# A change to a kernel

A Trainium2 kernel in raw Bass. Each change is traced through the code before it is run; then its result is given, and at the end why.

## The inputs

From the reference program:

~~~python
D_MODEL = 2048
BATCH = 1
SEQ = 128
DEPTH = 2
DEC_BATCH = 1
DEC_SEQ = 128
PAST_LEN = 128
GRID_W = 64
N_MIXERS = 2
N_HEADS = 16
HEAD_DIM = D_MODEL // N_HEADS
NA_ROWS_MAX = 8
NA_COLS = 16
RPB_R = 2 * NA_ROWS_MAX - 1
RPB_C = 2 * NA_COLS - 1
S5_CH = 16
S5_GROUPS = D_MODEL // S5_CH
S5_P = 64
Q_BLOCK = 128
EPS = 1e-6
DT_MIN = 0.001
DT_MAX = 0.1
kernel_name = "hybrid_na_s5_prefix_denoise_step"
_drawn_inputs = setup_inputs
def setup_inputs(seed: int = 0) -> dict:
    key = jax.random.key(seed)
    ks = jax.random.split(key, 32)
    f32 = jnp.float32
    d = D_MODEL
    sd = d ** -0.5
    def nrm(k, shape, s=1.0):
        return jax.random.normal(k, shape, f32) * s
    n_idx = jnp.arange(S5_P, dtype=f32)
    return {
        "x_prompt": nrm(ks[0], (BATCH, SEQ, d)),
        "x_sample": nrm(ks[1], (DEC_BATCH, DEC_SEQ, d)),
        "cache_l0_k": nrm(ks[2], (DEC_BATCH, PAST_LEN, N_HEADS, HEAD_DIM)),
        "cache_l0_v": nrm(ks[3], (DEC_BATCH, PAST_LEN, N_HEADS, HEAD_DIM)),
        "state_l1_s5": nrm(ks[4], (DEC_BATCH, 2, 2, S5_GROUPS, S5_P), 0.5),
        "c": nrm(ks[5], (DEC_BATCH, d)),
        "c_ctx": nrm(ks[6], (d,)),
        "l0_norm_g": 1.0 + nrm(ks[7], (d,), 0.1),
        "l0_w_ada": nrm(ks[8], (d, 3 * d), 0.5 * sd),
        "l0_b_ada": nrm(ks[9], (3 * d,), 0.01),
        "l0_w_in": nrm(ks[10], (d, 4 * d), sd),
        "l0_rpb": nrm(ks[11], (N_HEADS, RPB_R, RPB_C), 0.1),
        "l0_w_out": nrm(ks[12], (d, d), sd),
        "l1_norm_g": 1.0 + nrm(ks[13], (d,), 0.1),
        "l1_w_ada": nrm(ks[14], (d, 3 * d), 0.5 * sd),
        "l1_b_ada": nrm(ks[15], (3 * d,), 0.01),
        "l1_w_in": nrm(ks[16], (d, 2 * d), sd),
        "l1_a_re": -0.5 + nrm(ks[17], (2, S5_GROUPS, S5_P), 0.01),
        "l1_a_im": jnp.pi * n_idx + nrm(ks[18], (2, S5_GROUPS, S5_P), 0.01),
        "l1_log_dt": jax.random.uniform(ks[19], (2, S5_GROUPS), f32,
                                        minval=math.log(DT_MIN), maxval=math.log(DT_MAX)),
        "l1_b_re": nrm(ks[20], (2, S5_GROUPS, S5_P, S5_CH), (2.0 * S5_CH) ** -0.5),
        "l1_b_im": nrm(ks[21], (2, S5_GROUPS, S5_P, S5_CH), (2.0 * S5_CH) ** -0.5),
        "l1_c_re": nrm(ks[22], (2, S5_GROUPS, S5_CH, S5_P), (2.0 * S5_P) ** -0.5),
        "l1_c_im": nrm(ks[23], (2, S5_GROUPS, S5_CH, S5_P), (2.0 * S5_P) ** -0.5),
        "l1_d": nrm(ks[24], (d,)),
        "l1_w_glu": nrm(ks[25], (d, d), sd),
        "l1_b_glu": nrm(ks[26], (d,), 0.01),
        "l1_w_out": nrm(ks[27], (d, d), sd),
        "final_norm_g": 1.0 + nrm(ks[28], (d,), 0.1),
    }
def setup_inputs(seed=0):
    import zlib
    import numpy as np
    out = dict(_drawn_inputs(seed))
    spreads = {}
    factors = {'cache_l0_k': 2.937,
     'l0_b_ada': 4.257,
     'l0_rpb': 64.0,
     'l1_b_ada': 3.047,
     'l1_a_re': 20.615,
     'l1_b_glu': 64.0,
     'l1_c_re': 3.219,
     'l1_c_im': 3.234}
    for name, (base, spread) in spreads.items():
        noise = np.random.default_rng([zlib.crc32(name.encode()), seed]).standard_normal(out[name].shape)
        drawn = base * np.exp(spread * noise) if base else spread * noise
        out[name] = __import__('jax').numpy.asarray(drawn.astype(out[name].dtype))
    for name, factor in factors.items():
        out[name] = (out[name] * factor).astype(out[name].dtype)
    return out
~~~

## The kernel

This version passes the check below. Parts that the changes do not touch are left out, as marked.

~~~python
import math
from contextlib import ExitStack
import concourse.bass as bass
from concourse import mybir
import numpy as np
F32 = mybir.dt.float32
F32R = mybir.dt.float32r
ALU = mybir.AluOpType
ACT = mybir.ActivationFunctionType
AX = mybir.AxisListType.X
P = 128
D = 2048
KT = D // P
NS = 2
BN = 512
CK = 4
# ... lines 17 to 20 left out
QSCALE = float(P) ** -0.5
# ... lines 22 to 27 left out
NW = 4
# ... lines 29 to 31 left out
NQ = 4 * NW
GQ = 2 * NR // 4
B_IN0, B_OUT0, B_IN1, B_GLU, B_OUT1, B_END = 0, 16, 20, 28, 32, 36
# ... lines 35 to 41 stand in the diff
TG = KT // 2
# ... lines 43 to 61 stand in the diff
TICK, TICKS2, PER_UNIT = 1.11, 1.85, 2.8
def scan_plan():
    sums, starts, ends, ticks = [U_AT[0] + 2, U_AT[1] + 2, None, None], [None] * NW, [None] * NW, {}
    done, room = [0] * NW, 0.0
    for k in range(sums[0], UB * B_END):
        room = min(room + PER_UNIT, 2 * PER_UNIT)
        while True:
            due = [w for w in range(NW) if sums[w] is not None and k >= sums[w] + 4 and done[w] < NCH]
# ... lines 70 to 93 left out
def place(k):
    if k < T_IN0 * UB:
        return k % T_IN0, k // T_IN0
    j = k - UB * B_TURNS
    if 0 <= j < 3 * UB:
        return B_TURNS + j // 2 % 3, 2 * (j // 6) + j % 2
# ... lines 100 to 111 stand in the diff
    return next(((w, k - x) for w, x in enumerate(starts) if 0 <= k - x < n), None)
def quarters_at(starts, k):
    return [(w, q) for w, x in enumerate(starts) for q in range(4) if x + (q // 2 if w == NW - 1 else q) == k]
def outputs_at(k):
    return [(w, k - x) for w, x in enumerate(Y_AT) if 0 <= k - x < 4]
def ahead(k):
    return [(i, g) for i, units in enumerate(X_AT) for g, x in enumerate(units) if x == k]
# ... lines 119 to 137 stand in the diff
    return sum(x <= b for x in FIN_B)
def ada_order(b):
    return sum(ada_beside(x) for x in range(b))
def build(nc, d):
    with ExitStack() as ctx:
        K = 1024
# ... lines 144 to 150 left out
        araw = at("araw", [P, 2, CK * BN], 64 * K)
# ... lines 152 to 156 left out
        WA = at("WA", [P, NS, D], 144 * K)
        m = 160 * K
        const = at("const", [P, 2 * P + 2 * KT], m)
        ident = const[:, 0:P]
# ... lines 161 to 170 left out
        adasb = at("adasb", [P, 2, BN], m + 10 * K)
# ... lines 172 to 174 left out
        qkvz = at("qkvz", [P, 4, NS, BN], 112 * K)
        qT = at("qT", [P, NS, BN], ar)
        kT = at("kT", [P, NS, BN], ar + 4 * K)
        pr = at("pr", [P, 3, BN], ar + 8 * K)
        pT = at("pT", [P, 3, BN], ar)
# ... lines 180 to 216 left out
        ps = ctx.enter_context(nc.psum_tensor("ps", [P, 8, BN], F32))
        band_d = nc.dram_tensor("band_scratch", (NW, 4, 4, 2, S5C, NDL * S5C), F32).ap()
# ... lines 219 to 228 left out
        s_araw = [sem(f"araw_in{i}") for i in range(2)]
        s_hi, s_lo, s_wused = sem("w_hi"), sem("w_lo"), sem("w_used")
        s_ada0, s_ada1 = sem("ada_early_used"), sem("ada_used")
        s_cz, s_cond, s_adasb = sem("cond_zero"), sem("cond_ready"), sem("ada_sb")
        s_adaE, s_adaEout = sem("ada_early_fin"), sem("ada_early_out")
        s_adafin, s_adaout, s_bg = sem("ada_fin"), sem("ada_out"), sem("bgate_in")
        s_growout, s_gatein = sem("gate_rows_stored"), sem("gate_in")
        s_evA, s_evV = sem("acc_evacuated_act"), sem("acc_evacuated_dve")
        s_tp, s_taff, s_xhi, s_xlo = sem("t_pe"), sem("t_affine"), sem("x_hi"), sem("x_lo")
        s_dve, s_pool = sem("dve_order"), sem("pool_order")
        s_ang, s_exp, s_pow = sem("s5_angles"), sem("s5_exp"), sem("s5_powers")
        s_pwb, s_pwc = sem("b_powers"), sem("c_powers")
        s_btm, s_btT, s_bs = sem("b_table"), sem("b_tr"), sem("b_staged")
# ... lines 242 to 244 left out
        s_band, s_bandsb, s_bandd, s_bandout = sem("band_pe"), sem("band_sb"), sem("band_d"), sem("band_stored")
        s_attin, s_kvout = sem("att_in"), sem("kv_out")
        s_qT, s_qTsb, s_kT, s_kTsb = sem("qT_pe"), sem("qT_sb"), sem("kT_pe"), sem("kT_sb")
        s_sc, s_sub, s_prob = sem("scores"), sem("scores_shifted"), sem("probs")
        s_pT, s_pTsb, s_pv, s_og = sem("pT_pe"), sem("pT_sb"), sem("pv"), sem("gated_o")
# ... lines 250 to 273 left out
        def wait_evacuated(eng, b):
            if b < B_OUT0:
                eng.wait_ge(s_evA, NS * (b + 1))
            elif b < B_IN1:
                eng.wait_ge(s_evV, NS * (b - B_OUT0 + 1))
            elif b < B_GLU:
                eng.wait_ge(s_evA, NS * (B_OUT0 + b - B_IN1 + 1))
            else:
                eng.wait_ge(s_evV, NS * (B_IN1 - B_OUT0 + b - B_GLU + 1))
# ... lines 283 to 296 left out
        def _(sp):
# ... lines 298 to 309 left out
            def store_u(w):
                for st in range(NS):
                    sp.wait_ge(s_evA, NS * (B_OUT0 + w) + st + 1)
                    sp.dma_start(u_d[st * P:(st + 1) * P, w * BN:(w + 1) * BN], ub[w % 2][:, st]).then_inc(s_ubout[w % 2], 16)
            def load_u(w):
                sp.wait_ge(s_ubout[w % 2], 32 * (w // 2 + 1))
                if w == 0:
                    sp.wait_ge(s_adaout, GATE1 + 1)
                else:
                    sp.wait_ge(s_u2p, 2 * w)
# ... lines 320 to 324 left out
            for g in range(B_END * NCK):
# ... lines 326 to 328 left out
                for e in [2 * p + i for p in pairs_at(g) for i in range(2)]:
                    if e >= E_SLOTS:
                        sp.wait_ge(s_ada0, e - E_SLOTS + 1)
                    dst, landed = early_slot(e)
                    sp.dma_start(dst, d["wada"][e // NCK, :, e % NCK]).then_inc(landed, 16)
                if g >= 4:
                    sp.wait_ge(s_wused, 2 * (g - 3))
                slot = w_slot(g)[0]
                sp.dma_start(raw[:, slot], d["w"][g]).then_inc(s_raw[slot], 16)
                for w in range(NW):
                    if g == NCK * (B_IN1 + w + 1) + 3:
# ... lines 340 to 355 stand in the diff
            sp.wait_ge(s_fin, 2)
            sp.dma_start(d["y"][1, :, 0:2 * BN], X[:, 1, 0:2 * BN]).then_inc(s_out, 16)
            sp.wait_ge(s_out, 48)
        @block.gpsimd
        def _(pool):
# ... lines 361 to 407 left out
            def store_bands(w):
                pool.wait_ge(s_bandd, 4 * (w + 1))
# ... lines 410 to 416 left out
            def gate_rows(lay):
                pool.wait_ge(s_adaout, (GATE0, GATE1)[lay] + 1)
# ... lines 419 to 430 left out
            for hb in range(NH // HB):
                if hb >= 1:
                    pool.wait_ge(s_pv, hb)
# ... lines 434 to 440 stand in the diff
                    gate_bias(1)
                    gate_load(0)
                quarter(3 * hb + 1)
                pool.wait_ge(s_evA, NS * (4 * hb + 2))
                pool.dma_start(d["new_k"][:, hb * BN:(hb + 1) * BN], qkvz[:, 1, 0]).then_inc(s_kvout, 16)
                quarter(3 * hb + 2)
                pool.wait_ge(s_evA, NS * (4 * hb + 3))
                pool.dma_start(d["new_v"][:, hb * BN:(hb + 1) * BN], qkvz[:, 2, 0]).then_inc(s_kvout, 16)
# ... lines 449 to 456 left out
            for half in range(2):
                pool.wait_ge(s_bsout[half], 16 * NQ)
# ... lines 459 to 543 left out
        def _(pe):
            mm = nc.tensor.matmul
            tr = nc.tensor.transpose
# ... lines 547 to 552 left out
            def ada_early(p):
                for e in (2 * p, 2 * p + 1):
# ... lines 555 to 560 stand in the diff
                        kt = e % NCK * CK + i
                        for j in range(4):
                            c0 = i * BN + j * P
                            last = mm(ps[32 * j:32 * j + 32, 4, 0:P], cT32[:, kt], src[:, c0:c0 + P],
# ... lines 565 to 583 stand in the diff
                                    pe.wait_ge(s_qTsb, 2 * (n // 3 + 1))
                                if n < 12 and n % 3 == 2:
# ... lines 586 to 593 stand in the diff
                                    src = bt[:, ri, 4 * half + 2 * r:4 * half + 2 * r + 2].rearrange("p e c -> p (e c)")
                                    last = tr(ps[:, table_bank(n, half), c0:c0 + P], src, ident[:])
                            last.then_inc(s_btT, 1)
# ... lines 597 to 605 stand in the diff
                            for ri in range(2):
                                for j in range(4):
                                    lhs = (bbf, bbb)[half][:, ri, 2 * j:2 * j + 2].rearrange("p e c -> p (e c)")
                                    j0 = (0, 2)[half]
                                    rhs = ce[:, ri, j0:j0 + CH].rearrange("p s (j e) c -> p e s j c", e=2)[:, :, :, j]
                                    out = ps[32 * j:32 * j + 32, table_bank(n, 0), half * P:(half + 1) * P]
# ... lines 612 to 614 left out
            def transposed(i, g):
                n = TG * i + g
                src = (WA, WA, WA, Y, WA)[i]
                if i == 0:
                    pe.wait_ge(s_xn, g // 2 + 1)
                if i == 1:
                    pe.wait_ge(s_og, 2 * (g // 2 + 1) if g < 4 else 8)
                    if g == 0:
                        pe.wait_ge(s_adasb, EARLY + 2)
                if i == 2:
                    pe.wait_ge((s_xnv, s_xn)[g // 2 % 2], (1, 5)[g // 2 % 2] + g // 4)
                if i == 3:
                    pe.wait_ge(s_yin[g // 2], 16)
                    if g == 0:
                        pe.wait_ge(s_uTsb, 2 * NW)
                        pe.wait_ge(s_Ssb, 4 * 4 * NW)
                if i == 4:
                    pe.wait_ge(s_g, 2 * (g // 2 + 1))
# ... lines 633 to 638 stand in the diff
                    for st in range(NS):
                        last = tr(ps[:, x_bank(n), (2 * k + st) * P:(2 * k + st + 1) * P],
                                  src[:, st, (2 * g + k) * P:(2 * g + k + 1) * P], ident[:])
                last.then_inc(s_tp, 1)
            def unit(k0, b, u):
                if b in STAGES:
# ... lines 645 to 652 stand in the diff
                    last = products(k0, b, u, (1,))
                else:
                    last = products(k0, b, u, range(NS))
                last.then_inc(s_wused, 1)
# ... lines 657 to 666 left out
            def last_block(b):
                wait_evacuated(pe, b - 2)
                for st in range(NS):
                    for u in range(UB):
                        if st == 0:
                            pe.wait_ge(s_lo, UB * b + u + 1)
                        last = products(UB * b + u, b, u, (st,))
                    last.then_inc(s_last, 1)
            def q_or_k(src, dst_bank, s):
                for st in range(NS):
# ... lines 677 to 720 stand in the diff
                        c = slice(h * P, (h + 1) * P)
                        mm(ps[:, 5, c], pT[:, 0, c], qkvz[:, 2, 0, c], start=True, stop=True)
                        mm(ps[:, 6, c], pT[:, 1, c], qkvz[:, 2, 1, c], start=True, stop=False)
# ... lines 724 to 738 stand in the diff
                            pe.wait_ge(s_adasb, EARLY + n // KT - 1)
                        pe.wait_ge(s_araw[n % 2], 16 * ((N_EARLY + E_SLOTS - 1) // E_SLOTS + n // 2 + 1))
                        ada_tile(n % KT, araw[:, n % 2]).then_inc(s_ada1, 1)
            def s5_transposed(w):
                pe.wait_ge(s_u2p, 2 * (w + 1))
                if w == 0:
                    pe.wait_ge(s_adaout, fins(B_END))
# ... lines 746 to 803 left out
            ada_early(1)
            pe.wait_ge(s_const, 16)
            transposed(0, 0)
            early_columns(0)
            for k in range(NU - UB):
                b, u = place(k)
                if u == 0 and b == B_IN1:
                    pe.wait_ge(s_bandd, NQ)
# ... lines 812 to 825 stand in the diff
            last_block(B_END - 1)
        @block.scalar
        def _(act):
            af = nc.scalar.activation
# ... lines 830 to 832 left out
            af(cT32[:, :, 0:NS], condT[:], ACT.Silu).then_inc(s_cond, 1)
# ... lines 834 to 845 left out
            def root(i):
                act.wait_ge(s_rstd, 2 * i + 1)
                af(stat[:, 8 * i + 4:8 * i + 6], stat[:, 8 * i + 2:8 * i + 4], ACT.Sqrt).then_inc(s_stat, 1)
                act.wait_ge(s_rstd, 2 * i + 2)
            def scale_rows(i, src, dst, blocks):
                for c in blocks:
                    cols = slice(c * BN, (c + 1) * BN)
                    for st in range(NS):
                        last = af(dst[:, st, cols], src[:, st, cols], ACT.Copy, scale=stat[:, 8 * i + 6 + st:8 * i + 7 + st])
                    last.then_inc(s_xn, 1)
            def poles():
                act.wait_ge(s_pole, 16 * 3)
                af(tmp[:, 3], tmp[:, 0], ACT.Exp).then_inc(s_exp, 1)
            def pole_angles():
                act.wait_ge(s_ang, 1)
                af(tmp[:, 5], tmp[:, 4], ACT.Exp)
                af(tmp[:, 9], tmp[:, 8], ACT.Sin)
                af(tmp[:, 10], tmp[:, 8], ACT.Sin, scale=0.5).then_inc(s_mag, 1)
            def adasb_early(c):
                act.wait_ge(s_ada0, NCK * (c + 1))
                if c >= 2:
                    act.wait_ge(s_adaE, c - 1)
                af(adasb[:, c % 2, 0:P], ps[:, 4, 0:P], ACT.Copy).then_inc(s_adasb, 1)
            def tables(k):
# ... lines 870 to 876 stand in the diff
                            af(bs[:, half].rearrange("p x c -> p (x c)"), ps[:, table_bank(n, half)], ACT.Copy).then_inc(s_bs, 1)
                            c0 = (n % 4 * 2 + half) * BN
                            act.wait_ge(s_bs, 2 * n + half + 1)
                            act.dma_start(bt_d[n // 4, :, c0:c0 + BN], bs[:, half].rearrange("p x c -> p (x c)")).then_inc(s_bsout[half], 16)
                    if k == units[3]:
# ... lines 882 to 886 left out
                        af(bands[:, n % 4, :, 0:CH - 1], bank[:, P:2 * P].rearrange("p (e k c) -> p e k c", e=2, c=S5C)[
                            :, :, 0:CH - 1], ACT.Copy).then_inc(s_bandsb, 1)
# ... lines 889 to 895 left out
            def split(k):
                g = k // 2
                slot, loads = w_slot(g)
                act.wait_ge(s_raw[slot], 16 * loads)
                last = NU - UB
                if 4 <= k < last:
                    act.wait_ge(s_wused, k - 3)
                if k >= last + 4:
                    act.wait_ge(s_wused, k - 7)
                src = raw[:, slot, (k % 2) * 2 * BN:(k % 2 + 1) * 2 * BN]
                af(whi_at(k).rearrange("p k c -> p (k c)"), src, ACT.Copy).then_inc(s_hi, 1)
            def high(i, g):
                n = TG * i + g
                act.wait_ge(s_tp, n + 1)
                done = TG // 2 * (i // 2) + g // 2 + 1
                if i in (0, 2) and g % 2 == 0:
                    act.wait_ge(s_taff, done)
                elif i in (0, 2):
                    if i == 0:
                        act.wait_ge(s_adaEout, g + 1)
                    if i == 2 and g == 1:
                        act.wait_ge(s_adaout, SCALE1 + 1)
                    for k in range(2):
                        for st in range(NS):
                            kt = 2 * g + k
                            x = ps[:, x_bank(n), (2 * k + st) * P:(2 * k + st + 1) * P]
                            last = af(x, x, ACT.Identity, bias=shT[:, i // 2, kt, st:st + 1],
                                      scale=gsT[:, i // 2, kt, st:st + 1])
                    last.then_inc(s_tact, 1)
                    act.wait_ge(s_tact, done)
                af(xhi[:, 2 * g:2 * g + 2].rearrange("p k s c -> p (k s c)"), ps[:, x_bank(n)], ACT.Copy).then_inc(s_xhi, 1)
            def evacuate_in0(b):
                hb, j = b // 4, b % 4
                if hb >= 1:
                    if j == 0:
                        act.wait_ge(s_qT, hb)
                    elif j == 1:
                        act.wait_ge(s_kT, hb)
                        act.wait_ge(s_kvout, 32 * hb)
                    elif j == 2:
                        act.wait_ge(s_pv, hb)
                        act.wait_ge(s_kvout, 32 * hb)
                    else:
# ... lines 939 to 961 stand in the diff
                    for i in range(3):
                        af(pT[:, i], ps[:, 5 + i], ACT.Copy).then_inc(s_pTsb, 1)
            def s5_ordered(w):
# ... lines 965 to 969 left out
                for e in range(2):
                    dst = u2p[:].rearrange("p v (e t c) -> p v e t c", e=2, t=CH)[:, :, e]
                    af(dst, u2[:, :, e].rearrange("p t (v c) -> p v t c", c=S5C), ACT.Copy).then_inc(s_u2p, 1)
            def s5_transposed(w, i):
                act.wait_ge(s_uT, 2 * w + i + 1)
                dst = utf[:, w].rearrange("p (g v) m -> p v g m", g=2)[:, 4 * i:4 * i + 4]
                af(dst, ps[:, 5 + i].rearrange("p (v g m) -> p v g m", v=4, g=2), ACT.Copy).then_inc(s_uTsb, 1)
# ... lines 977 to 1007 left out
            def s5_outputs(w, q):
# ... lines 1009 to 1014 left out
                af(dst, bank.rearrange("p (r t c) -> p t r c", r=4, t=CH), ACT.Gelu_apprx_tanh).then_inc(s_ysb, 1)
# ... lines 1016 to 1022 left out
            def s5_beside(k):
# ... lines 1024 to 1034 left out
                if k == Y_AT[NW - 1] + 4:
                    act.wait_ge(s_fsT, 1)
                    act.wait_ge(s_y, 4 * NW)
                    af(fso[:].rearrange("p i c -> p (i c)"), ps[:, 6, 0:2 * P], ACT.Copy).then_inc(s_fso, 1)
# ... lines 1039 to 1045 stand in the diff
                b, u = place(k)
# ... lines 1047 to 1053 stand in the diff
                    act.wait_ge(s_ada1, KT * fins(b))
# ... lines 1055 to 1070 stand in the diff
                    if b < B_GLU and not B_OUT0 <= b < B_IN1:
                        act.wait_ge(s_wused, k + 1)
                    if b < B_OUT0:
                        evacuate_in0(b)
                    if B_IN1 <= b < B_IN1 + NW:
                        w = b - B_IN1
                        if w >= 2:
                            act.wait_ge(s_ubout[w % 2], 32 * (w // 2))
                        for st in range(NS):
                            af(ub[w % 2][:, st], ps[:, acc_bank(b) + st], ACT.Copy).then_inc(s_evA, 1)
# ... lines 1081 to 1083 left out
                    if B_IN1 + NW <= b < B_GLU:
                        c0 = (b - B_IN1 - NW) * BN
                        for st in range(NS):
                            af(WA[:, st, c0:c0 + BN], ps[:, acc_bank(b) + st], ACT.Silu).then_inc(s_evA, 1)
# ... lines 1088 to 1123 left out
        def _(dve):
# ... lines 1125 to 1226 left out
            def add_diagonals(n):
# ... lines 1228 to 1232 left out
                tt(diag, diag, dm[:, n % 4], ALU.add).then_inc(s_bandd, 1)
            def tables(k):
                for n in range(NQ):
                    units = table_units(n)
                    if k == units[0]:
                        b_bar(n)
                    for ri in range(2):
                        if k == units[0] + 1 + ri:
                            b_table(n, ri)
                        if k == units[2] + ri:
                            c_table(n, ri)
                    if k == units[4]:
# ... lines 1245 to 1251 stand in the diff
                t = modt[:, 0:2 * NS].rearrange("p (k s) -> p k s", s=NS)
                seq(tt(t, val[:, 2:4], bias[1], ALU.add))
                gain = gT[:, 0, kts].unsqueeze(2).to_broadcast([P, 2, NS])
                nc.vector.scalar_tensor_tensor(gsT[:, 0, kts], t, 1.0, gain, ALU.add, ALU.mult).then_inc(s_adaEout, 1)
                dve.wait_ge(s_adaEout, c + 1)
            def split(k):
                g = k // 2
                slot = w_slot(g)[0]
                dve.wait_ge(s_hi, k + 1)
                src = raw[:, slot, (k % 2) * 2 * BN:(k % 2 + 1) * 2 * BN]
                tt(wlo[:, slot, k % 2].rearrange("p k c -> p (k c)"), src,
                   whi_at(k).rearrange("p k c -> p (k c)").bitcast(F32), ALU.subtract).then_inc(s_lo, 1)
# ... lines 1264 to 1273 left out
            def low(i, g):
                n = TG * i + g
                dve.wait_ge(s_xhi, n + 1)
                tt(xlo[:, 2 * g:2 * g + 2].rearrange("p k s c -> p (k s c)"), ps[:, x_bank(n)],
                   xhi[:, 2 * g:2 * g + 2].rearrange("p k s c -> p (k s c)").bitcast(F32), ALU.subtract).then_inc(s_xlo, 1)
            def by_head(x):
# ... lines 1280 to 1287 stand in the diff
                    tr_ = nc.vector.tensor_reduce
                    tr_(asm[:, 0], by_head(ps[:, 5]), AX, ALU.max)
                    seq(tr_(asm[:, 2], by_head(ps[:, 7]), AX, ALU.max))
                    tt(by_head(pr[:, 0]), by_head(ps[:, 5]), over_keys(asm[:, 0]), ALU.subtract).then_inc(s_sub, 1)
                    seq(tt(pr[:, 1], ps[:, 6], bias_b[:], ALU.add))
                    seq(tr_(asm[:, 1], by_head(pr[:, 1]), AX, ALU.max))
# ... lines 1294 to 1314 stand in the diff
            def modulation(b, u):
                if u == 1 and b in (FIN_B[GATE0], FIN_B[GATE1]):
                    lay = (FIN_B[GATE0], FIN_B[GATE1]).index(b)
# ... lines 1318 to 1324 stand in the diff
                    a = 8 + 4 * group
                    bias = bT[:, a:a + 4].unsqueeze(3).to_broadcast([P, 4, 4, NS])
                    if group == SHIFT1:
                        tt(shT[:, 1].rearrange("p (j i) s -> p j i s", i=4), val, bias, ALU.add).then_inc(s_adaout, 1)
                    else:
                        t = modt[:, 0:KT * NS]
                        seq(tt(t.rearrange("p (j i s) -> p j i s", i=4, s=NS), val, bias, ALU.add))
                        gain = gT[:, 1].unsqueeze(2).to_broadcast([P, KT, NS])
                        nc.vector.scalar_tensor_tensor(gsT[:, 1], t.rearrange("p (k s) -> p k s", s=NS), 1.0, gain,
                                                       ALU.add, ALU.mult).then_inc(s_adaout, 1)
            def residual(b, lay, buf):
                c0 = b % 4 * BN
                dve.wait_ge(s_gatein, 16 * (lay + 1))
                for st in range(NS):
                    if st == 0:
                        dve.wait_ge(s_first, 4 * lay + b % 4 + 1)
                    else:
                        dve.wait_ge(s_wused, UB * (b + 1))
                    tt(buf[:, st], ps[:, acc_bank(b) + st], gate[:, st, c0:c0 + BN], ALU.mult).then_inc(s_evV, 1)
                    dve.wait_ge(s_evV, NS * (b - B_OUT0 if b < B_IN1 else 8 + b - B_OUT1) + st + 1)
# ... lines 1345 to 1390 left out
            pole_terms()
            early_columns(0)
# ... lines 1393 to 1399 stand in the diff
                for i, g in ahead(k):
                    if i == 2 and g < AHEAD:
                        continue
# ... lines 1403 to 1409 stand in the diff
                if k in YZ_AT:
                    w = YZ_AT.index(k)
                    if w == 0:
                        wait_evacuated(dve, B_GLU - 1)
                    dve.wait_ge(s_yin[w], 16)
# ... lines 1415 to 1422 stand in the diff
                    split(k + 1)
                    low(0, c)
                    split(k + 2)
# ... lines 1426 to 1438 stand in the diff
                        if b == B_OUT0:
                            dve.wait_ge(s_x2in, 32)
                        residual(b, 0, pr)
                    if b == B_IN1 - 1:
# ... lines 1443 to 1449 left out
                    if B_GLU <= b < B_OUT1:
                        c0 = (b - B_GLU) * BN
                        dve.wait_ge(s_wused, k + 1)
# ... lines 1453 to 1549 left out
    st = i["state_l1_s5"][0].reshape(2, 2, NW, 2, NR, S5P)
# ... lines 1551 to 1568 left out
~~~

## The check

Each version is built for the chip and then run in the instruction-level simulator with its race detector on. The run must end, and the outputs must be finite and agree with the reference within bounds. A version can fail by a data race, a semaphore race, a deadlock, NaN or inf, wrong values, a read of memory that it has not written, or a refusal by the build. The simulator fills memory that was never written with NaN and refuses most reads of bytes that still belong to an earlier tile. The race detector takes semaphore waits and drains, with what follows from them, as order. Queue order serves between TensorE's matmuls and transposes, except in the row-tile case below; on another engine it does not order a compute instruction's write after an earlier compute instruction's read, whatever the distance. It also counts as data races, when nothing orders them, two engines on one PSUM bank and 32-partition quadrant, reads included; two matmuls from different row tiles of one tiling mode into one bank and quadrant; and two Pool instructions in which different Q7 cores both read or both write the same 16 partitions, the cores being counted from each operand's start partition. A wait on an engine's compute instruction covers its earlier compute instructions. Most reads of SBUF or PSUM bytes last written under another tensor's name are refused, padding included.

## Change 1, to the kernel above

~~~diff
--- before.py
+++ after.py
@@ -35,7 +35,7 @@
 EARLY = 8
 E_SLOTS = 6
 N_EARLY = EARLY * NCK
-T_IN0 = 2
+T_IN0 = 3
 UB = 2 * NCK
 NU = B_END * UB
 AHEAD = 3
@@ -43,19 +43,21 @@
 STAGES = (B_IN0, B_OUT0, B_IN1, B_GLU, B_OUT1)
 def table_units(n):
     if n < 3:
-        return ((3, 8, 6, 10, 10), (11, 15, 15, 19, 20), (17, 21, 20, 27, 28))[n]
+        return ((3, 8, 7, 14, 14), (11, 17, 18, 23, 23), (21, 29, 25, 30, 31))[n]
     if n < 12:
         steps = ((1, 5, 4, 7, 8), (9, 13, 11, 15, 16), (17, 21, 20, 27, 28))[n % 3]
         return tuple(UB * 4 * (n // 3) + u for u in steps)
     steps = ((1, 5, 4, 7, 8), (8, 12, 11, 15, 16), (16, 20, 19, 23, 24), (22, 27, 25, 29, 30))[n - 12]
     return tuple(UB * B_OUT0 + u for u in steps)
+def transposed_at(n):
+    return ((8, 11), (17, 20))[n] if n < 2 else (table_units(n)[1], table_units(n)[1] + 1)
 ROUND = 1.5 * 2.0 ** 23
 TWO_PI_HI = 6.28125
 TWO_PI_LO = 2 * math.pi - TWO_PI_HI
 def ada_beside(b):
-    return 2 <= b < 14 or B_OUT0 <= b < B_OUT0 + 4
+    return T_IN0 <= b < 15 or B_OUT0 <= b < B_OUT0 + 4
 GATE0, SHIFT1, SCALE1, GATE1 = range(4)
-FIN_B = (6, 10, 14, B_IN1)
+FIN_B = (7, 11, 15, B_IN1)
 B_TURNS = B_GLU
 ORDER_AT = tuple(UB * (B_IN1 + 1 + w) + 4 for w in range(NW))
 U_AT = tuple(x + 2 for x in ORDER_AT)
@@ -100,12 +102,14 @@
     return k // UB, k % UB
 def w_slot(g):
     return g % 4, g // 4 + 1
+def pair_unit(p):
+    return -1 if p < 2 else T_IN0 * ((p - 2) // 2) + (p - 2) % 2
+def eighth_at(k):
+    return k // T_IN0 + 1 if k < T_IN0 * (EARLY - 1) and k % T_IN0 == 1 else None
 def pairs_at(g):
-    if g < 2:
-        return ((0, 1), (2,))[g]
-    return tuple(p for p in (2 * g - 1, 2 * g) if p < N_EARLY // 2)
+    return tuple(p for p in range(N_EARLY // 2) if (g == 0 or 2 * g - 3.2 <= pair_unit(p) - 0.25) and pair_unit(p) - 0.25 < 2 * g - 1.2)
 def table_bank(n, half):
-    return 6 if n == 0 else 5 + half
+    return 5 if n < 2 else 5 + half
 def c_slot(n):
     return (n % 2, n // 2 + 1) if n < 8 else (n % 4, n // 4 + (3 if n % 4 < 2 else -1))
 def s5_at(starts, n, k):
@@ -119,19 +123,23 @@
 def tiles_gone(i, g):
     same = [x for x in range(g) if X_BANK[i][x] == X_BANK[i][g]]
     return TG * i + same[-1] + 1 if same else 0
-def q_at(hb):
-    return (1, 3) if hb else (2, 1)
-def k_at(hb):
-    return (2, 3) if hb else (2, 2)
+ATTENTION = ("q", "k", "scores", "softmax", "exp", "sums", "pT", "pv", "div", "gated")
+ATT_0 = (24, 25, 26, 27, 28, 29, 32, 33, 33, 34)
+ATT_HB = (11, 19, 23, 24, 25, 26, 29, 30, 30, 31)
+def attention_at(k, what):
+    i = ATTENTION.index(what)
+    return next((hb for hb in range(4) if k == (32 * hb + ATT_HB[i] if hb else ATT_0[i])), None)
 def splits_at(k):
     last = UB * (B_END - 1)
-    if k in (14, 15):
-        return (2 * k - 12, 2 * k - 11)
+    if k < 29:
+        return {21: (22,), 22: (23, 24), 23: (25,), 24: (26, 27), 25: (28,), 26: (29, 30), 27: (31,), 28: (32,)}.get(k, ())
     if k < last - 2:
         return (k + 4,)
     return {last - 2: (last + 2, last + 3), last - 1: (last + 4, last + 5), last: (last + 6, last + 7)}.get(k, ())
 def acc_bank(b):
-    return 4 if b == B_TURNS + 2 else 2 * ((b + (b > B_TURNS + 2)) % 2)
+    if b < T_IN0:
+        return (0, 2, 6)[b]
+    return 4 if b == B_TURNS + 2 else 2 * ((b + 1 + (b > B_TURNS + 2)) % 2)
 def x_bank(n):
     return X_BANK[n // TG][n % TG]
 def fins(b):
@@ -340,16 +348,14 @@
                         store_u(w)
                     if g == NCK * (B_IN1 + w + 1) + 4:
                         load_u(w)
-                if g == 9:
-                    for c in range(2):
-                        sp.wait_ge(s_ada0, N_EARLY - 1 + c)
-                        sp.dma_start(araw[:, c], d["wadag"][0, :, c]).then_inc(s_araw[c], 16)
                 b, half = (g // NCK - 1, 1) if g % NCK == 1 else (g // NCK, 0)
-                if g % 2 == 1 and (b, half) > (2, 0) and ada_beside(b):
+                if g % 2 == 1 and ada_beside(b):
                     for c in (2 * half, 2 * half + 1):
                         n = NCK * ada_order(b) + c
                         if n >= 2:
                             sp.wait_ge(s_ada1, n - 1)
+                        else:
+                            sp.wait_ge(s_ada0, N_EARLY - 1 + n)
                         sp.dma_start(araw[:, n % 2], d["wadag"][n // KT, :, n % KT]).then_inc(s_araw[n % 2], 16)
             sp.wait_ge(s_fin, 1)
             sp.dma_start(d["y"][0], X[:, 0]).then_inc(s_out, 16)
@@ -434,7 +440,7 @@
                     attention_inputs(hb)
                 quarter(3 * hb)
                 if hb == 0:
-                    pool.wait_ge(s_wused, 14)
+                    pool.wait_ge(s_wused, 20)
                     attention_inputs(hb)
                 if hb == 2:
                     gate_rows(0)
@@ -555,6 +561,7 @@
                     c = e // NCK
                     if e % NCK == 0 and c >= 1:
                         pe.wait_ge(s_adasb, c)
+                        pe.wait_ge(s_adaEout, c)
                     src, landed = early_slot(e)
                     pe.wait_ge(landed, 16 * (e // E_SLOTS + 1))
                     for i in range(CK):
@@ -565,19 +572,21 @@
                                       start=kt == 0, stop=kt == KT - 1)
                     last.then_inc(s_ada0, 1)
             def early_columns(c):
-                if c >= 4:
-                    pe.wait_ge(s_adaEout, c - 3)
+                if c >= 2:
+                    pe.wait_ge(s_adaEout, c - 1)
                 pe.wait_ge(s_adasb, c + 1)
-                tr(ps[:, 7, c % 4 * P:(c % 4 + 1) * P], adasb[:, c % 2, 0:P], ident[:]).then_inc(s_adaE, 1)
+                tr(ps[:, 4, (1 + c % 2) * P:(2 + c % 2) * P], adasb[:, c % 2, 0:P], ident[:]).then_inc(s_adaE, 1)
             def tables(k):
                 for n in range(NQ):
                     units = table_units(n)
                     for half in range(2):
-                        if k == units[1] + half:
+                        if k == transposed_at(n)[half]:
                             if half == 0:
                                 pe.wait_ge(s_btm, 2 * (n + 1))
-                                if n >= 1:
+                                if n >= 2:
                                     pe.wait_ge(s_xlo, TG * (1 + n // 12))
+                                if n == 2:
+                                    pe.wait_ge(s_sub, 3)
                                 if n >= 3:
                                     pe.wait_ge(s_og, 2 * min(n // 3, 4))
                                 if 3 <= n < 12 and n % 3 == 1:
@@ -586,8 +595,10 @@
                                     pe.wait_ge(s_kTsb, 2 * (n // 3 + 1))
                                 if n >= 1:
                                     pe.wait_ge(s_bandd, n)
-                            if n == 0 and half == 1:
-                                pe.wait_ge(s_bs, 1)
+                            if n < 2:
+                                pe.wait_ge(s_xlo, (k + 2) // T_IN0 + 1)
+                                if half == 1:
+                                    pe.wait_ge(s_bs, 2 * n + 1)
                             for r in range(2):
                                 for ri in range(2):
                                     c0 = (2 * r + ri) * P
@@ -597,9 +608,9 @@
                     if k == units[3]:
                         pe.wait_ge(s_ctm, 2 * (n + 1))
                         pe.wait_ge(s_ends, n + 1)
-                        pe.wait_ge(s_bs, 2 * n + (2 if n == 0 else 1))
-                        if n == 1:
-                            pe.wait_ge(s_kTsb, 2)
+                        pe.wait_ge(s_bs, 2 * n + (2 if n < 2 else 1))
+                        if n == 0:
+                            pe.wait_ge(s_xlo, (k + 2) // T_IN0 + 1)
                         if n < 12 and n % 3 == 2:
                             pe.wait_ge(s_sub, 3 * (n // 3 + 1))
                         for half in range(2):
@@ -633,6 +644,10 @@
                     if g == 0:
                         wait_evacuated(pe, B_TURNS + 2)
                         pe.wait_ge(s_fso, 1)
+                if i == 0 and g in (4, 5, 7):
+                    pe.wait_ge(s_bs, {4: 1, 5: 2, 7: 3}[g])
+                if i == 0 and g == 6:
+                    pe.wait_ge(s_bandd, 1)
                 if tiles_gone(i, g):
                     pe.wait_ge(s_xlo, tiles_gone(i, g))
                 for k in range(2):
@@ -645,8 +660,8 @@
                     pe.wait_ge(s_xlo, TG * STAGES.index(b) + u + 1)
                 if u == 0 and b == B_TURNS + 2:
                     pe.wait_ge(s_xlo, TG * STAGES.index(B_TURNS) + AHEAD)
-                elif u == 0 and b >= 2:
-                    wait_evacuated(pe, b - 3 if b in (B_TURNS + 3, B_TURNS + 4) else b - 2)
+                elif u == 0 and b >= T_IN0:
+                    wait_evacuated(pe, b - 3 if b in (T_IN0, T_IN0 + 1, B_TURNS + 3, B_TURNS + 4) else b - 2)
                 pe.wait_ge(s_lo, k0 + 1)
                 if u == UB - 1 and (B_OUT0 <= b < B_IN1 or b >= B_OUT1):
                     products(k0, b, u, (0,)).then_inc(s_first, 1)
@@ -677,44 +692,55 @@
                     for h in range(HB):
                         last = tr(ps[:, dst_bank + st, h * P:(h + 1) * P], src[:, st, h * P:(h + 1) * P], ident[:])
                 last.then_inc(s, 1)
-            def attention(hb, b, u):
-                j = b % 4
-                if (j, u) == q_at(hb):
+            def attention(k, b):
+                hb = attention_at(k, "q")
+                if hb is not None:
                     wait_evacuated(pe, 4 * hb)
-                    pe.wait_ge(s_bandd, 3 * hb + 1)
+                    pe.wait_ge(s_bandd, 3 * hb + 1 if hb else 2)
                     pe.wait_ge(s_bs, 2 * (3 * hb + 1) if hb else 4)
                     if hb >= 1:
                         pe.wait_ge(s_og, 2 * hb)
-                    q_or_k(qkvz[:, 0], 5, s_qT)
-                if (j, u) == k_at(hb):
+                    else:
+                        pe.wait_ge(s_adaEout, EARLY)
+                    q_or_k(qkvz[:, 0], 5 if hb else 4, s_qT)
+                hb = attention_at(k, "k")
+                if hb is not None:
                     wait_evacuated(pe, 4 * hb + 1)
                     pe.wait_ge(s_qTsb, 2 * (hb + 1))
                     if hb >= 1:
                         pe.wait_ge(s_bandd, 3 * hb + 2)
                         pe.wait_ge(s_bs, 2 * (3 * hb + 2))
+                    else:
+                        wait_evacuated(pe, T_IN0 - 1)
                     q_or_k(qkvz[:, 1], 5, s_kT)
-                if (j, u) == (2, 7):
+                hb = attention_at(k, "scores")
+                if hb is not None:
                     pe.wait_ge(s_kTsb, 2 * (hb + 1))
-                    pe.wait_ge(s_bs, 2 * (3 * hb + 3))
+                    if hb >= 1:
+                        pe.wait_ge(s_bs, 2 * (3 * hb + 3))
                     pe.wait_ge(s_attin, 48 * (hb + 1))
-                    pe.wait_ge(s_adaout, fins(b))
+                    if fins(b):
+                        pe.wait_ge(s_adaout, fins(b))
                     for h in range(HB):
                         c = slice(h * P, (h + 1) * P)
                         mm(ps[:, 5, c], qT[:, 0, c], kT[:, 0, c], start=True, stop=True)
                         mm(ps[:, 6, c], qT[:, 1, c], kT[:, 1, c], start=True, stop=True)
                         last = mm(ps[:, 7, c], qT[:, 1, c], kc_b[:, c], start=True, stop=True)
                     last.then_inc(s_sc, 1)
-                if (j, u) == (3, 5):
+                hb = attention_at(k, "pT")
+                if hb is not None:
                     pe.wait_ge(s_prob, 3 * (hb + 1))
                     pe.wait_ge(s_bandd, 3 * hb + 3)
+                    pe.wait_ge(s_bs, 2 * (3 * hb + 3))
                     for i in range(3):
-                        if i == 2:
+                        if i == 2 and hb >= 1:
                             pe.wait_ge(s_adaout, fins(b))
                         for h in range(HB):
                             c = slice(h * P, (h + 1) * P)
                             last = tr(ps[:, 5 + i, c], pr[:, i, c], ident[:])
                     last.then_inc(s_pT, 1)
-                if (j, u) == (3, 6):
+                hb = attention_at(k, "pv")
+                if hb is not None:
                     wait_evacuated(pe, 4 * hb + 2)
                     pe.wait_ge(s_pTsb, 3 * (hb + 1))
                     for h in range(HB):
@@ -724,15 +750,17 @@
                         last = mm(ps[:, 6, c], pT[:, 2, c], vc_b[:, c], start=False, stop=True)
                     last.then_inc(s_pv, 1)
             def modulation(b, u):
-                if b in (FIN_B[SHIFT1], FIN_B[SCALE1]) and u == 2:
+                if b in (FIN_B[SHIFT1], FIN_B[SCALE1]) and u == 3:
                     pe.wait_ge(s_adasb, EARLY + fins(b) - 1)
-                    pe.wait_ge(s_pTsb, 3 * (b // 4))
+                    pe.wait_ge(s_sub, 3 * (b // 4 + 1))
                     for i in range(4):
                         last = tr(ps[:, 7, i * P:(i + 1) * P], adasb[:, 0, i * P:(i + 1) * P], ident[:])
                     last.then_inc(s_adafin, 1)
                 if ada_beside(b) and u % 4 == 3:
                     for c in (u // 2 - 1, u // 2):
                         n = NCK * ada_order(b) + c
+                        if n == 0:
+                            pe.wait_ge(s_qTsb, 2)
                         if n == KT * SHIFT1:
                             pe.wait_ge(s_adaout, GATE0 + 1)
                         elif n in (KT * SCALE1, KT * GATE1):
@@ -812,14 +840,14 @@
                     pe.wait_ge(s_bs, 2 * NQ)
                 for i, g in ahead(k):
                     transposed(i, g)
-                if k < 2 * EARLY - 2:
-                    ada_early(k + 2)
-                    if k % 2 == 1:
-                        transposed(0, (k + 1) // 2)
-                        early_columns((k + 1) // 2)
+                for p in range(2, N_EARLY // 2):
+                    if k == pair_unit(p):
+                        ada_early(p)
+                if eighth_at(k):
+                    transposed(0, eighth_at(k))
+                    early_columns(eighth_at(k))
                 unit(k, b, u)
-                if b < B_OUT0:
-                    attention(b // 4, b, u)
+                attention(k, b)
                 tables(k)
                 modulation(b, u)
                 s5_beside(k)
@@ -870,7 +898,7 @@
                 for n in range(NQ):
                     units = table_units(n)
                     for half in range(2):
-                        if k == units[1] + half:
+                        if k == transposed_at(n)[half]:
                             if n >= 1:
                                 act.wait_ge(s_bsout[half], 16 * n)
                             act.wait_ge(s_btT, 2 * n + half + 1)
@@ -939,23 +967,27 @@
                         act.wait_ge(s_og, 2 * hb)
                 for st in range(NS):
                     af(qkvz[:, j, st], ps[:, acc_bank(b) + st], ACT.Silu if j == 3 else ACT.Copy).then_inc(s_evA, 1)
-            def attention(hb, j, u):
-                if (j, u) == q_at(hb):
+            def attention(k):
+                hb = attention_at(k, "q")
+                if hb is not None:
                     act.wait_ge(s_qT, hb + 1)
                     if hb >= 1:
                         act.wait_ge(s_sc, hb)
                         act.wait_ge(s_pv, hb)
                     for st in range(NS):
-                        af(qT[:, st], ps[:, 5 + st], ACT.Copy, scale=QSCALE).then_inc(s_qTsb, 1)
-                if (j, u) == k_at(hb):
+                        af(qT[:, st], ps[:, (5 if hb else 4) + st], ACT.Copy, scale=QSCALE).then_inc(s_qTsb, 1)
+                hb = attention_at(k, "k")
+                if hb is not None:
                     act.wait_ge(s_kT, hb + 1)
                     for st in range(NS):
                         af(kT[:, st], ps[:, 5 + st], ACT.Copy).then_inc(s_kTsb, 1)
-                if (j, u) == (3, 1):
+                hb = attention_at(k, "exp")
+                if hb is not None:
                     for i in range(3):
                         act.wait_ge(s_sub, 3 * hb + i + 1)
                         af(pr[:, i], pr[:, i], ACT.Exp).then_inc(s_prob, 1)
-                if (j, u) == (3, 5):
+                hb = attention_at(k, "pT")
+                if hb is not None:
                     act.wait_ge(s_pT, hb + 1)
                     if hb >= 1:
                         act.wait_ge(s_pv, hb)
@@ -1039,7 +1071,6 @@
             adasb_early(0)
             split(0)
             high(0, 0)
-            split(1)
             pole_angles()
             scale_rows(0, WA, WA, (1,))
             for k in range(NU):
@@ -1047,7 +1078,7 @@
                 for i, g in ahead(k):
                     if i != 2 or g >= AHEAD:
                         high(i, g)
-                if k >= 2 * EARLY - 2 and k != UB * B_IN1 - 1:
+                if k >= T_IN0 * (EARLY - 1) and k != UB * B_IN1 - 1:
                     for x in splits_at(k):
                         split(x)
                 if u == 0 and b in (FIN_B[SHIFT1], FIN_B[SCALE1]):
@@ -1055,16 +1086,16 @@
                     if b == FIN_B[SCALE1]:
                         act.wait_ge(s_adafin, 1)
                     af(adasb[:, 0], ps[:, 4], ACT.Copy).then_inc(s_adasb, 1)
-                if k < 2 * EARLY - 2 and k % 2 == 1:
-                    c = (k + 1) // 2
-                    adasb_early(c)
+                if k < T_IN0 * (EARLY - 1) and k % T_IN0 == 0:
                     split(k + 1)
-                    high(0, c)
+                if eighth_at(k):
+                    adasb_early(eighth_at(k))
+                    split(k + 1)
+                    high(0, eighth_at(k))
                     split(k + 2)
-                if k in (2, 6):
-                    scale_rows(0, WA, WA, (k // 4 + 2,))
-                if b < B_OUT0:
-                    attention(b // 4, b % 4, u)
+                if k in (5, 11):
+                    scale_rows(0, WA, WA, (k // 6 + 2,))
+                attention(k)
                 tables(k)
                 s5_beside(k)
                 if u == UB - 1:
@@ -1245,7 +1276,7 @@
                         add_diagonals(n)
             def early_columns(c):
                 dve.wait_ge(s_adaE, c + 1)
-                val = ps[:, 7, c % 4 * P:(c % 4 + 1) * P].rearrange("p (j x) -> p j x", x=32)[:, :, 0:NS]
+                val = ps[:, 4, (1 + c % 2) * P:(2 + c % 2) * P].rearrange("p (j x) -> p j x", x=32)[:, :, 0:NS]
                 a, i, kts = c // 2, 2 * (c % 2), slice(2 * c, 2 * c + 2)
                 bias = [bT[:, a + 4 * isc, i:i + 2].unsqueeze(2).to_broadcast([P, 2, NS]) for isc in range(2)]
                 tt(shT[:, 0, kts], val[:, 0:2], bias[0], ALU.add)
@@ -1280,8 +1311,9 @@
                 return x.rearrange("p (h c) -> p h c", h=HB)
             def over_keys(x):
                 return x.unsqueeze(2).to_broadcast([P, HB, P])
-            def attention(hb, j, u):
-                if (j, u) == (3, 0):
+            def attention(k):
+                hb = attention_at(k, "softmax")
+                if hb is not None:
                     dve.wait_ge(s_sc, hb + 1)
                     if hb >= 1:
                         dve.wait_ge(s_pT, hb)
@@ -1294,21 +1326,24 @@
                     seq(tt(asm[:, 3], asm[:, 1], asm[:, 2], ALU.max))
                     tt(by_head(pr[:, 1]), by_head(pr[:, 1]), over_keys(asm[:, 3]), ALU.subtract).then_inc(s_sub, 1)
                     tt(by_head(pr[:, 2]), by_head(ps[:, 7]), over_keys(asm[:, 3]), ALU.subtract).then_inc(s_sub, 1)
-                if (j, u) == (3, 2):
+                hb = attention_at(k, "sums")
+                if hb is not None:
                     dve.wait_ge(s_prob, 3 * (hb + 1))
                     for i in range(3):
                         last = nc.vector.tensor_reduce(asm[:, 4 + i], by_head(pr[:, i]), AX, ALU.add)
                     seq(last)
                     seq(tt(asm[:, 5], asm[:, 5], asm[:, 6], ALU.add))
                     seq(nc.vector.reciprocal(asm[:, 8:10], asm[:, 4:6]))
-                if (j, u) == (3, 6):
+                hb = attention_at(k, "div")
+                if hb is not None:
                     dve.wait_ge(s_pv, hb + 1)
                     if hb >= 1:
                         dve.wait_ge(s_og, 2 * hb)
                     for st in range(NS):
                         last = tt(by_head(tmo[:, st]), by_head(ps[:, 5 + st]), over_keys(asm[:, 8 + st]), ALU.mult)
                     seq(last)
-                if (j, u) == (3, 7):
+                hb = attention_at(k, "gated")
+                if hb is not None:
                     for st in range(NS):
                         dve.wait_ge(s_evA, NS * (4 * hb + 3) + st + 1)
                         tt(WA[:, st, hb * BN:(hb + 1) * BN], tmo[:, st], qkvz[:, 3, st], ALU.mult).then_inc(s_og, 1)
@@ -1318,7 +1353,7 @@
                     dve.wait_ge(s_ada1, KT * fins(b))
                     dve.wait_ge(s_bg, 16 * (lay + 1))
                     tt(bgate[:], ps[:, 4], bgate[:], ALU.add).then_inc(s_adaout, 1)
-                if u == 3 and b in (FIN_B[SHIFT1], FIN_B[SCALE1]):
+                if u == 4 and b in (FIN_B[SHIFT1], FIN_B[SCALE1]):
                     dve.wait_ge(s_adafin, fins(b) - 1)
                     val = ps[:, 7].rearrange("p (i j x) -> p j i x", i=4, x=32)[:, :, :, 0:NS]
                     group = fins(b) - 1
@@ -1393,7 +1428,6 @@
             modulated(0, 0)
             split(0)
             low(0, 0)
-            split(1)
             for k in range(NU):
                 s5_beside(k + 1)
                 b, u = place(k)
@@ -1403,7 +1437,7 @@
                     if i == 2 and g % 2 == 0:
                         modulated(i, g)
                     low(i, g)
-                if k >= 2 * EARLY - 2 and k != UB * B_IN1 - 1:
+                if k >= T_IN0 * (EARLY - 1) and k != UB * B_IN1 - 1:
                     for x in splits_at(k):
                         split(x)
                 modulation(b, u)
@@ -1415,8 +1449,10 @@
                     cols = slice(w * BN, (w + 1) * BN)
                     tt(WA[:, :, cols], WA[:, :, cols], Y[:, :, cols], ALU.mult).then_inc(s_yz, 1)
                     dve.wait_ge(s_yz, w + 1)
-                if k < 2 * EARLY - 2 and k % 2 == 1:
-                    c = (k + 1) // 2
+                if k < T_IN0 * (EARLY - 1) and k % T_IN0 == 0:
+                    split(k + 1)
+                if eighth_at(k):
+                    c = eighth_at(k)
                     early_columns(c)
                     if c % 2 == 0:
                         modulated(0, c)
@@ -1426,13 +1462,11 @@
                 if k == 0:
                     first_power()
                     power(1, 1)
-                if k == 1:
+                if k == 2:
                     power(2, 1)
                     power(2, 2)
-                if k == 2:
                     factors()
-                if b < B_OUT0:
-                    attention(b // 4, b % 4, u)
+                attention(k)
                 tables(k)
                 if u == UB - 1:
                     if B_OUT0 <= b < B_IN1:
~~~

### Trace

1. Hunks in order.
- Constants: `T_IN0` 2→3; `table_units(n<3)`; new `transposed_at`; `ada_beside` is 3..14 and 16..19; `FIN_B` = (7,11,15,20).
- `pair_unit`, `eighth_at`, `pairs_at`: early ada loads (`s_ada0`, araw).
- `table_bank`: n<2 in bank 5. `attention_at` replaces the (j,u) tests. `splits_at` has new entries below 29. `acc_bank`: b<3 gives 0, 2, 6, then flipped parity.
- SP: the `g == 9` araw block goes; n<2 waits on `s_ada0`. Pool: `s_wused` 14→20.
- PE: early columns move from bank 7 to bank 4; new waits in `tables`, `transposed`, `unit`, `attention`, `modulation`; new loop calls.
- ACT and DVE: the same moves, splits in threes, modulation read at u==4, powers at k==2.

2. Blocks and accumulators. `place` gives k=0→(0,0), k=1→(1,0), k=2→(2,0), k=23→(2,7), k=24→(3,0). Banks are 0-1, 2-3, 6-7; then b=3→0, b=4→2, b=5→0. Is each pair evacuated before reuse? b=3 and b=4 wait for b-3 (blocks 0 and 1), and b=5 for b-2=3, which used bank 0. At the turns 28→2, 29→0, 30→4, 31→2 (last 28, b-3), 32→0 (last 29, b-3), 33→2 (last 31, b-2). All match.

3. Early ada in bank 4. Pairs 2, 3 run at k=0, 1; 4, 5 at k=3, 4; pair 15 at 3·6+1=19. Eighth c comes at k=3c-2, after its second pair. The group writes columns 0:128, and the transposes write 128:384 of the same bank. Can a transpose clear `has_written` bits inside an open group? It is issued after pair 2c+1 closes group c and before group c+1 starts, so no group is open. PSUM collision: ACT reads bank 4 before `s_adasb` c+1, on which the transpose waits. DVE reads the columns before `s_adaEout`, and group c waits `pe.wait_ge(s_adaEout, c)`, which follows `early_columns(c-1)`. That added line closes the bank conflict.

4. Does that wait deadlock? At k=0 PE needs `s_adaEout`≥1. DVE runs `early_columns(0)` in its preamble, needing PE's own preamble transpose and ACT's `adasb_early(0)`, also preamble. For c=7 (pair 14, k=18) DVE delivers 7 at k=16. No cycle.

5. Loads. `pairs_at`: g=0→0,1; g=1→2,3 (-0.25 and 0.75 below 0.8); g=2→4; g=3→5; g=4→6,7; g=10→15 (18.75 below 18.8). Each pair appears once. Pair p waits for slots freed by pair p-3: pair 7 needs `s_ada0` 10, from pair 4 at k=3, while units 2 and 3 already have raw g=1. Pair 15 needs 26, from pair 12 at k=15. No cycle. araw n=0,1 is now loaded at g=15 after `s_ada0` 31 and 32, the use counts of e=30 and 31; PE reads it at k=27. The count 6+n//2+1 on `s_araw` still holds.

6. Splits. Preamble 0; k=0: 1; k=1: 2,3; k=3: 4; k=4: 5,6; k=18: 19; k=19: 20,21; then k=21: 22; 22: 23,24; 23: 25; 24: 26,27; 25: 28; 26: 29,30; 27: 31; 28: 32; 29: 33. No gap or repeat, and ACT and DVE use the same order. Split(6) needs `s_wused` 3, unit 2, available before PE's k=4. Split(27) at k=24 needs 24, unit 23, whose low part came at k=22. Closed.

7. Bank 5 shared by x tiles and tables. `X_BANK` is left out; the new waits fit x tiles in bank 5. Table 0 half 0 at k=8 waits `s_xlo` (10//3)+1=4, tile 3 of k=7. Tile 4 (k=10) waits `s_bs` 1. Half 1 at k=11 waits 5 and `s_bs` 1. Tile 5 (k=13) waits `s_bs` 2. Band 0 at k=14 waits `s_xlo` 6; tile 6 (k=16) waits `s_bandd` 1. Table 1 half 0 at k=17 waits 7; tile 7 (k=19) waits `s_bs` 3; half 1 at k=20 waits 8; band 1 at k=23 waits `s_bs` 4. Every handover has its reader's semaphore.

8. Attention 0. q at k=24 writes banks 4, 5 after `s_adaEout` 8, `s_bandd` 2 and `s_bs` 4. k at 25 writes 5, 6 after `s_qTsb` 2 and evacuation of block 2, which held 6-7. Scores at 26 write 5-7. Table 2 at k=29 waits `s_sub` 3, the last reader of the scores; pT at 32 waits `s_bandd` 3 and `s_bs` 6. Ada tile n=0 in bank 4 (k=27) waits `s_qTsb` 2. The old q_at/k_at waits all have counterparts.

9. Bank 7 at blocks 11 and 15. The shift transpose at u=3 (k=91) waits `s_sub` 9, scores of hb=2 consumed at k=88. DVE reads at u=4; pT at k=93 waits `s_adaout` fins(11)=2 before writing bank 7. Block 15: `s_sub` 12, then `s_adaout` 3. ACT's `adasb` count is 9 then 10, matching EARLY+fins-1. Twelve blocks of four tiles give `s_ada1` 48 at k=119, before block 15.

10. Pool: does `s_wused` 20 before `quarter(1)` starve something? It covers unit 19, issued after pair 15, as 14 covered unit 13 before. Were DVE to need quarter 1 in `c_table(1)` at k=18, split(19) already ran that unit, and PE's k=19 work needs DVE only through k=16, so 20 is reachable. Were it needed in `b_bar(1)` at k=11, the pair would lock; those bodies are left out. Likewise whether overwriting `bbf`/`bbb` waits for band 0 at k=14 is unseen.

11. Stage 1 tiles: `pe.wait_ge(s_adasb, EARLY + 2)` is now met at k=120, formerly 112. Were `X_AT[1][0]` at or before 120, ACT would sit in `high` first. That table is left out; nothing printed shows it so early.

12. Weighing. No printed line leaves a race, an unwritten read or a cycle. Wrong values look unlikely, since arithmetic is unchanged and group starts are clean. The riskiest new access is the early-column read in bank 4 beside the next ada group, closed by `pe.wait_ge(s_adaEout, c)`. The remaining risk is a deadlock in unseen bodies. The forecast is a pass.

Verdict before the run: it passes the check (chance of passing: 75 in 100).

### Result

The version passed the check. It also gave the right result on a Trainium2 chip.

## Why change 1 passed

A near version failed with a data race:

~~~text
PsumBankConflict: PSUM bank conflict (core 0): PE WRITE(ps) and the earlier DVE READ(ps) both use PSUM bank 4, partitions 0-31, and nothing orders them: the earlier instruction is DVE instruction #15 and engine PE is only synchronized with DVE instructions through #6.
Prior Instruction I-9791 : DVE TensorTensor out=[dt.float32@modt_64_set:[[64, 128], [1, 4]]] in=[dt.float32@ps_set+2240:[[4096, 128], [32, 2], [1, 2]], dt.float32@const_59_set+144:[[288, 128], [1, 2], [0, 2]]] op=AluOpType.add  update:S[dve_order]++1
[cut]
~~~

From that version to this one:

~~~diff
--- before.py
+++ after.py
@@ -562,4 +562,5 @@
                     if e % NCK == 0 and c >= 1:
                         pe.wait_ge(s_adasb, c)
+                        pe.wait_ge(s_adaEout, c)
                     src, landed = early_slot(e)
                     pe.wait_ge(landed, 16 * (e // E_SLOTS + 1))
~~~

The sharpest risk is bank 4. The change moves the early-column transposes from bank 7 into `ps[:, 4, (1 + c % 2) * P:(2 + c % 2) * P]`, beside the early ada accumulator in columns 0:128. Group c's first matmul follows `pe.wait_ge(s_adasb, c)`, which covers only ACT's read of the accumulator. For c = 1, DVE may still be reading the transposed columns of c-1. `pe.wait_ge(s_adaEout, c)` waits for the last DVE instruction of `early_columns(c-1)`, and a wait on an engine's compute instruction covers its earlier compute instructions.

The near version differs only by that line. Its message names a PE write and a DVE read in bank 4. Offset 2240 is 2048 + 192, so column 128 + 64: `val[:, 2:4]` for even c, in `tt(t, val[:, 2:4], bias[1], ALU.add)`. Likely this is c = 0 against pair 2 (e = 4) at k = 0, since PE had seen DVE only through #6.

In the earlier kernel bank 7 held those columns, so the `s_adasb` wait was enough. The deciding rule, two engines on one bank and quadrant, is in the check, and the message applies it to bank 4, partitions 0-31; the Trainium skill's PSUM page states the same as a hardware error, at disjoint columns too.

The trace in hindsight. Step 3 decided it, naming the access and line whose absence failed in the near run. Two details are false. Step 5: "g=10→15": `pairs_at(10)` gives (14, 15), since 16.8 ≤ 17.75 and 18.75 < 18.8; each pair still appears once. Step 10: "needs DVE only through k=16": unit 19 also waits `s_lo` 20, from `split(19)` in DVE's k = 18, still ahead of `tables(18)`. Steps 7, 10 and 11 rested on left-out lines (`X_BANK`, the bodies of `b_bar` and `c_table`, the reuse of `bbf`/`bbb`, `X_AT`). The simulator pass settles those doubts for the checker; the chip run shows a right result there too.

To carry over. When a change moves a transposed result into the PSUM bank of a running accumulator, check that the next accumulation's first matmul waits for every engine that reads that bank, not only for the reader of the accumulator's own columns.
